# A change to a kernel

A Trainium2 kernel in raw Bass. Each change is traced through the code before it is run; then its result is given, and at the end why.

## The inputs

From the reference program:

~~~python
D_MODEL = 1024
BATCH = 1
SEQ = 256
DEPTH = 1
CHUNK = 64
D_MIX = D_MODEL
ATTN_HEADS = 8
ATTN_KV_HEADS = 2
HEAD_DIM = 64
ATTN_GROUP = ATTN_HEADS // ATTN_KV_HEADS
WINDOW = 128
WIN_CHUNKS = WINDOW // CHUNK
BAND = (WIN_CHUNKS + 1) * CHUNK
D_ATTN = ATTN_HEADS * HEAD_DIM
D_KV = ATTN_KV_HEADS * HEAD_DIM
POOL_WINDOWS = (2, 4, 8, 16)
POOL_GROUPS = len(POOL_WINDOWS)
D_POOL = D_MIX - D_ATTN
POOL_GROUP_DIM = D_POOL // POOL_GROUPS
D_IN = D_ATTN + 2 * D_KV + D_POOL
REL_BUCKETS = 32
REL_MAX_DIST = 128
PEER_KEYS = 128
PEER_EXPERTS = PEER_KEYS * PEER_KEYS
PEER_HEADS = 8
PEER_TOPK = 16
PEER_QDIM = 256
PEER_HALF = PEER_QDIM // 2
PEER_TOKEN_BLOCK = 128
EPS = 1e-6
NEG_INF = -1e30
N_HEADS = 8
HEAD_DIM_2 = D_MODEL // N_HEADS
ATTN_WIDTH = N_HEADS * HEAD_DIM_2
ROT_DIM = HEAD_DIM_2 // 4
ROPE_THETA = 500000.0
MOBA_BLOCK = 256
MOBA_TOPK = 3
Q_CHUNK = 32
LRU_WIDTH = D_MODEL
LRU_BLOCKS = 4
LRU_BLOCK_WIDTH = LRU_WIDTH // LRU_BLOCKS
CONV_WIDTH = 4
LRU_C = 8.0
def setup_inputs(seed=0):
    out = dict(first_inputs(seed))
    for name, value in second_inputs(seed + 1).items():
        if name != "x":
            out[name + "_2"] = value
    return out
def setup_inputs(seed=0):
    import zlib
    import numpy as np
    out = dict(_drawn_inputs(seed))
    spreads = {}
    factors = {'norm1_g': 3.441,
     'q_norm_g': 8.0,
     'k_norm_g': 8.0,
     'attn_sinks': 8.0,
     'pool_scale': 11.863,
     'norm2_g': 56.696,
     'b_rg_a_2': 64.0,
     'b_rg_i_2': 64.0,
     'rel_bias': 3.382,
     'attn_pre_norm_2': 6.232,
     'attn_post_norm_2': 32.027,
     'conv_b_2': 43.223,
     'mlp_pre_norm_2': 28.8,
     'mlp_post_norm_2': 33.855}
    for name, (base, spread) in spreads.items():
        noise = np.random.default_rng([zlib.crc32(name.encode()), seed]).standard_normal(out[name].shape)
        drawn = base * np.exp(spread * noise) if base else spread * noise
        out[name] = jnp.asarray(drawn.astype(out[name].dtype))
    for name, factor in factors.items():
        out[name] = (out[name] * factor).astype(out[name].dtype)
    return out
~~~

## The kernel

This version passes the check below. Parts that the changes do not touch are left out, as marked.

~~~python
import math
from contextlib import ExitStack
import numpy as np
import concourse.bass as bass
from concourse import mybir
F32 = mybir.dt.float32
F32R = mybir.dt.float32r
U32 = mybir.dt.uint32
ALU = mybir.AluOpType
ACT = mybir.ActivationFunctionType
AX = mybir.AxisListType.X
P = 128
SEQ = 256
NT = SEQ // P
D = 1024
NC_ = D // P
EPS = 1e-6
NEG = -1e30
FLT_LOW = -3.0e38
HEADS = 8
KV = 2
HD = 64
QK_COLS = (HEADS + KV) * HD
CHUNK = 64
REL_LO = -(P + P - 1)
REL_N = 384
POOL_WINDOWS = (2, 4, 8, 16)
PAD = 16
PH = 8
TOPK = 16
NKEYS = 128
SLOTS = NT * TOPK
TOPK_STAGES = 17
ROT = 32
HD2 = 128
RING = 4
SPLIT = 4
AHEAD = 3
SPLIT_FIRST = 27
GRING = 8
W_Q, W_KV, W_P, W_OUT, W_PQ = 0, 4, 6, 10, 18
W_QK2, W_XG2, W_V2, W_GATES = 34, 50, 66, 74
W_BA, W_BL, W_OUT2, W_MLP, W_END = 90, 98, 106, 114, 178
F_P, F_PQ, F_QK2, F_XG2, F_RG, F_GATES = 0, 4, 20, 36, 52, 68
F_BA, F_BL, F_UP = 84, 92, 100
C_N1, C_PS, C_AP, C_CW, C_CB, C_BA, C_BI, C_LAM, C_MP, C_END = 0, 8, 12, 20, 52, 60, 68, 76, 84, 92
def bc(ap, axis, n):
    a = ap.unsqueeze(axis)
    shape = list(a.shape)
    shape[axis] = n
    return a.broadcast_to(shape)
def build(nc, A, out):
    ctx = ExitStack()
    with ctx:
        def sb(name, shape, dt=F32):
            return ctx.enter_context(nc.sbuf_tensor(name, shape, dt))
        def sem(name):
            return ctx.enter_context(nc.semaphore(name))
        ps = ctx.enter_context(nc.psum_tensor("ps", [P, 8, 512], F32))
        def banks(b, n=1):
            return ps[:, b:b + n, :].rearrange("p b n -> p (b n)")
        ring = sb("ring", [P, RING, 1024])
        x = sb("x", [P, NT, D])
        xn = sb("xn", [P, NT, D])
        w_hl = sb("w_hl", [P, SPLIT, 2, 1024], F32R)
        xT = sb("xT", [P, 2, NC_, SEQ], F32R)
        with nc.sbuf_tensor("arena", [P, 16384], F32) as arena:
# ... lines 68 to 71 left out
        bias = sb("bias", [P, HEADS, SEQ])
        causal = sb("causal", [P, SEQ])
        prob = sb("prob", [P, 3072])
        row_gain = sb("row_gain", [P, D])
        ident = sb("ident", [P, P])
# ... lines 77 to 81 left out
        rel_sb = sb("rel_sb", [32, HEADS])
        iota16 = sb("iota16", [P, TOPK])
        ssq = sb("ssq", [P, NT])
        msq = sb("msq", [P, NT])
        root = sb("root", [P, NT])
        rinv = sb("rinv", [P, NT])
        qk_ss = sb("qk_ss", [P, 2 * 10])
# ... lines 89 to 99 left out
        def view(buf, at, *dims):
            n = math.prod(dims)
            names = " ".join(f"d{i}" for i in range(len(dims)))
            return buf[:, at:at + n].rearrange(
                f"p ({names}) -> p {names}", **{f"d{i}": v for i, v in enumerate(dims)})
# ... lines 105 to 133 left out
        def prob_group(b, g):
            if b == 0:
                return arena[:, 2560 + 512 * g:3072 + 512 * g]
            if g < 4:
                return arena[:, 2048 + 512 * g:2560 + 512 * g]
            return bias[:, 2 * g - 8:2 * g - 6, :].rearrange("p a b -> p (a b)")
# ... lines 140 to 163 left out
        rel_dram = nc.dram_tensor("rel_scratch", (HEADS, P, REL_N), F32).ap()
# ... lines 165 to 167 left out
        w_ready = [sem(f"w_ready{i}") for i in range(RING)]
        w_used, w_hi, w_lo, rgw_ld = map(sem, ("w_used", "w_hi", "w_lo", "rgw_ld"))
        const_ready = sem("const_ready")
        sq_done, ms_done, root_done, inv_done = map(sem, ("sq_done", "ms_done", "root_done", "inv_done"))
        xn_done, tr_done, xT_act, xT_dve = map(sem, ("xn_done", "tr_done", "xT_act", "xT_dve"))
        rel_mm, rel_cp = sem("rel_mm"), sem("rel_cp")
        qksq_done, v1_done, qkms, qkroot, qkinv_s, qk_scaled, qn_done = map(
            sem, ("qksq_done", "v1_done", "qkms", "qkroot", "qkinv_s", "qk_scaled", "qn_done"))
        rg_done, proj_evac, gated_evac = map(sem, ("rg_done", "proj_evac", "gated_evac"))
# ... lines 177 to 180 left out
            sem, ("s_done", "s_evac", "mx_step", "negm_done", "exp_done", "den_step", "p_done"))
        pT_done, pT_evac, pv_done, o_evac, oT_done, aT_done, aT_lo = map(
            sem, ("pT_done", "pT_evac", "pv_done", "o_evac", "oT_done", "aT_done", "aT_lo"))
        mlp_done, mix_added = sem("mlp_done"), sem("mix_added")
        spx, spa = sem("spx"), sem("spa")
        sc_done, sc_evac = sem("sc_done"), sem("sc_evac")
        tk = sem("tk")
# ... lines 188 to 197 left out
        post_step, hid_done = map(sem, ("post_step", "hid_done"))
        def hold(eng, s, value):
            eng.wait_ge(s, value)
            eng.sem_inc(passed[eng.engine], 1)
# ... lines 202 to 204 left out
        def _(sp_):
            for t in range(NT):
                sp_.dma_start(x[:, t, :], A["x"][:, t, :]).then_inc(x_ld[t], 16)
            for n in range(RING):
                sp_.dma_start(ring[:, n, :], A["weights"][n]).then_inc(w_ready[n], 16)
            groups = (W_END - RING) // RING
            with sp_.Fori(0, groups) as j:
                for s in range(RING):
                    sp_.wait_ge(w_lo, j * RING + (s + 1))
                    sp_.dma_start(ring[:, s, :], A["weights"][RING * (j + 1) + s]).then_inc(w_ready[s], 16)
            for n in range(RING * (groups + 1), W_END):
                sp_.wait_ge(w_lo, n - RING + 1)
                sp_.dma_start(ring[:, n % RING, :], A["weights"][n]).then_inc(w_ready[n % RING], 16)
        @block.gpsimd
        def _(pool):
            pool.memset(ident[:], 0.0).then_inc(const_ready, 1)
            pool.memset(zeros[:], 0.0).then_inc(const_ready, 1)
            pool.memset(causal[:], 0.0).then_inc(const_ready, 1)
            pool.iota(iota16[:], [[1, TOPK]], base=0, channel_multiplier=0,
                      allow_small_or_imprecise_dtypes=True).then_inc(const_ready, 1)
            pool.memset(pp[:, :, 0:PAD], 0.0).then_inc(const_ready, 1)
            pool.wait_ge(const_ready, 5)
            pool.affine_select(out=ident[:], in_=ident[:], compare_op=ALU.not_equal, fill=1.0, base=0,
                               pattern=[[-1, P]], channel_multiplier=1).then_inc(const_ready, 1)
            pool.affine_select(out=causal[:], in_=causal[:], compare_op=ALU.is_ge, fill=NEG, base=P,
                               pattern=[[-1, SEQ]], channel_multiplier=1).then_inc(const_ready, 1)
            def split_lo(n, i=None):
                if i is None:
                    pool.wait_ge(w_hi, n + 1)
                else:
                    hold(pool, w_hi, i * 8 + (n + 1))
                pool.tensor_tensor(w_hl[:, n % SPLIT, 1, :], ring[:, n % RING, :],
                                   w_hl[:, n % SPLIT, 0, :].bitcast(F32), ALU.subtract).then_inc(w_lo, 1)
            with pool.Fori(0, SPLIT_FIRST // 8) as i:
                for n in range(8):
                    split_lo(n, i)
            for n in range(SPLIT_FIRST // 8 * 8, SPLIT_FIRST):
                split_lo(n)
            def gather(h, c):
                n = h * SLOTS + c
                if n >= GRING:
                    pool.wait_ge(v_used, n - GRING + 1)
                pool.indirect_dma_start(uv_ring[:, n % GRING, :], None, A["peer_uv"],
                                        bass.IndirectOffsetOnAxis(idx_all[:, h, c:c + 1], 0))\
                    .then_inc(uv_ready[n % GRING], 16)
            for h in range(PH):
                pool.wait_ge(tk, (h + 1) * TOPK_STAGES)
                for c in range(SLOTS):
                    gather(h, c)
                    n = SPLIT_FIRST + c - 1
                    if h == 0 and SPLIT_FIRST <= n < W_QK2:
                        split_lo(n)
            with pool.Fori(0, (W_END - W_QK2) // 8) as i:
                for n in range(W_QK2, W_QK2 + 8):
                    split_lo(n, i)
        @block.scalar
        def _(act):
# ... lines 262 to 269 left out
            act.dma_start(subk[:], A["subkeys"]).then_inc(srow_ld, 16)
            def square_sum(t, src):
                act.activation(xn[:, t, :], src, ACT.Square, accum_out=ssq[:, t:t + 1]).then_inc(sq_done, 1)
            def square_root(r):
                act.wait_ge(ms_done, r + 1)
                act.activation(root[:], msq[:], ACT.Sqrt).then_inc(root_done, 1)
            def split_hi(n, i=None, step=8):
                def at(value, scale):
                    return value if i is None else i * scale + value
                act.wait_ge(w_ready[n % RING], at(16 * (n // RING + 1), step // RING * 16))
                if n >= SPLIT:
                    act.wait_ge(w_used, at(n - SPLIT + 1, step))
                act.activation(w_hl[:, n % SPLIT, 0, :], ring[:, n % RING, :], ACT.Identity).then_inc(w_hi, 1)
            def evac_xT(k, gain):
                for c in range(NC_):
                    if c % 2 == 0:
                        act.wait_ge(tr_done, 4 * k + c // 2 + 1)
                    i = act.activation(xT[:, 0, c, :], banks(0, 4)[:, c * SEQ:(c + 1) * SEQ], ACT.Identity,
                                       scale=1.0 if gain is None else cols[:, gain + c:gain + c + 1])
                    if c % 2:
                        i.then_inc(xT_act, 1)
            def evac_proj(f, dst, func=ACT.Identity, bias=0.0):
                return act.activation(dst, banks(f % 2)[:, 0:SEQ], func, bias=bias)
            def loop_evac(f0, n0, i, m, dst, func=ACT.Identity):
                split_hi(n0 + m + AHEAD, i)
                act.wait_ge(w_used, i * 8 + (n0 + m + 1))
                act.activation(dst, banks((f0 + m) % 2)[:, 0:SEQ], func).then_inc(proj_evac, 1)
            act.wait_ge(x_ld[0], 16)
            square_sum(0, x[:, 0, :])
            square_root(0)
            for n in range(3):
                split_hi(n)
            act.wait_ge(cols_ld, 16)
            act.wait_ge(spx, 2)
            act.activation(sp[:, 1, :], sp[:, 0, :], ACT.Exp).then_inc(spa, 1)
            evac_xT(0, C_N1)
            act.wait_ge(rel_mm, 1)
            act.copy(rel_tab[0:HEADS, :], banks(7)[0:HEADS, 0:REL_N]).then_inc(rel_cp, 1)
            act.wait_ge(rel_cp, 1)
# ... lines 309 to 332 left out
            def prob_view(t):
                k = P * (t + 1)
                return prob[:, 1024 * t:1024 * t + HEADS * k].rearrange("p (h k) -> p h k", h=HEADS)
# ... lines 336 to 346 left out
            def evac_probT(b):
                for g in range(6):
                    act.wait_ge(pT_done, 6 * b + g + 1)
                    act.copy(prob_group(b, g), banks(4 * b + g % 2)).then_inc(pT_evac, 1)
# ... lines 351 to 358 left out
            for t in range(NT):
                act.wait_ge(oT_done, t + 1)
                act.activation(yT[:, 0, 0:4, t * P:(t + 1) * P],
                               banks(t).rearrange("p (c n) -> p c n", c=4), ACT.Identity).then_inc(aT_done, 1)
            for n in range(W_OUT + AHEAD + 5, W_PQ + AHEAD):
                split_hi(n)
            for t in range(NT):
                act.wait_ge(mix_added, t + 1)
                act.activation(xn[:, t, :], x[:, t, :], ACT.Square, accum_out=ssq[:, t:t + 1]).then_inc(sq_done, 1)
            square_root(1)
            evac_xT(1, None)
            def queries(i):
                def query(m):
                    split_hi(W_PQ + 8 * i + m + AHEAD)
                    act.wait_ge(w_used, i * 8 + (W_PQ + m + 1))
                    act.activation(qpT[:, m // 2 % 2, m % 2, :], banks((F_PQ + m) % 2)[:, 0:SEQ],
                                   ACT.Identity).then_inc(proj_evac, 1)
                def scores_out(hh):
                    act.wait_ge(sc_done, i * 4 + (hh + 1))
                    act.activation(sc_all[:, i * 4 + hh, :],
                                   banks(6 + hh % 2), ACT.Identity).then_inc(sc_evac, 1)
                for m in range(8):
                    query(m)
                    if m % 2 == 0 and m:
                        scores_out(m // 2 - 1)
                scores_out(3)
            def gate_exps(h):
                act.wait_ge(tk, h * TOPK_STAGES + 10)
                if h >= 2:
                    act.wait_ge(gates_done, h - 1)
                for t in range(NT):
                    act.activation(ex[:, h % 2, t, :], best[:, t, :], ACT.Exp, bias=nbest[:, t:t + 1],
                                   accum_out=exs[:, h % 2, t:t + 1]).then_inc(ex_done, 1)
            def x2_square(t):
                act.wait_ge(x2_done, t + 1)
                act.activation(xn[:, t, :], x[:, t, :], ACT.Square, accum_out=ssq[:, t:t + 1]).then_inc(sq_done, 1)
            def pair_weights(h, p):
                n = h * SLOTS + 2 * p
                act.wait_ge(dots_done, n + 2)
                act.activation(gel[:, n:n + 2], acts[:, n:n + 2], ACT.Gelu).then_inc(gel_done, 1)
                act.wait_ge(w_done, n // 2 + 1)
                for m in (n, n + 1):
                    if m >= GRING:
                        act.wait_ge(v_used, m - GRING + 1)
                    act.activation(diag[:, m % GRING, :], ident[:], ACT.Identity,
                                   scale=wts[:, m:m + 1]).then_inc(diag_made, 1)
# ... lines 405 to 411 left out
                        gate_exps(h + 1)
                    if h == PH - 1 and p == 12:
                        x2_square(0)
            x2_square(1)
            square_root(2)
            act.dma_start(rg_w, A["rg_weights"]).then_inc(rgw_ld, 16)
            act.dma_start(rope_cos, A["rope_cos"]).then_inc(cst_ld, 16)
            act.dma_start(rope_sin, A["rope_sin"]).then_inc(cst_ld, 16)
            act.dma_start(row_gain[:], A["attn_post"].broadcast_to([P, D])).then_inc(row_ld, 16)
            evac_xT(2, C_AP)
            with act.Fori(0, 2) as i:
                for m in range(8):
                    loop_evac(F_QK2, W_QK2, i, m, projT[:, bass.ds(i * 8 + m, 1), :].rearrange("p a b -> p (a b)"))
# ... lines 425 to 450 left out
            def gate_evacs(first):
                for m in range(first, first + 8):
                    split_hi(W_GATES + m + AHEAD)
                    act.wait_ge(w_used, W_GATES + m + 1)
                    evac_proj(F_GATES + m, projT[:, 32 + m, :], ACT.Sigmoid).then_inc(proj_evac, 1)
# ... lines 456 to 464 left out
            gate_evacs(8)
            for n in range(W_BA + AHEAD, W_MLP + AHEAD):
                split_hi(n)
            act.wait_ge(w_used, W_OUT2 + 8)
            square_sum(0, banks(4, 2))
            square_sum(1, banks(6, 2))
            square_root(3)
            for t in range(NT):
                act.wait_ge(post_step, 2 * t + 2)
                act.activation(xn[:, t, :], x[:, t, :], ACT.Square, accum_out=ssq[:, t:t + 1]).then_inc(sq_done, 1)
            act.dma_start(row_gain[:], A["mlp_post"].broadcast_to([P, D])).then_inc(row_ld, 16)
            square_root(4)
            evac_xT(3, C_MP)
            def mlp_turn(i):
                for m in range(16):
                    if not isinstance(i, int):
                        split_hi(W_MLP + m + AHEAD, i, 16)
                    elif W_MLP + 16 * i + m + AHEAD < W_END:
                        split_hi(W_MLP + 16 * i + m + AHEAD)
                    if m < 8:
                        act.wait_ge(w_used, i * 16 + (W_MLP + m + 1))
                        act.activation(hid[:, m, :], banks((F_UP + m) % 2)[:, 0:SEQ], ACT.Relu).then_inc(proj_evac, 1)
            with act.Fori(0, 3) as i:
                mlp_turn(i)
            mlp_turn(3)
            act.wait_ge(mlp_done, 1)
            square_sum(0, banks(4, 2))
            square_sum(1, banks(6, 2))
            square_root(5)
            for t in range(NT):
                act.wait_ge(post_step, 4 + 2 * t + 2)
                act.dma_start(out[t], x[:, t, :]).then_inc(out_st, 16)
            act.wait_ge(out_st, 16 * NT)
        @block.vector
        def _(dve):
            def rstd(r):
                dve.wait_ge(sq_done, 2 * (r + 1))
                dve.tensor_scalar(msq[:], ssq[:], 1.0 / D, EPS, ALU.mult, ALU.add).then_inc(ms_done, 1)
                dve.wait_ge(root_done, r + 1)
                dve.reciprocal(rinv[:], root[:]).then_inc(inv_done, 1)
                dve.wait_ge(inv_done, r + 1)
            def normalised(with_gain=False):
                for t in range(NT):
                    if with_gain:
                        dve.scalar_tensor_tensor(out=xn[:, t, :], in0=x[:, t, :], scalar=rinv[:, t:t + 1],
                                                 in1=row_gain[:], op0=ALU.mult, op1=ALU.mult).then_inc(xn_done, 1)
                    else:
                        dve.tensor_scalar(xn[:, t, :], x[:, t, :], rinv[:, t:t + 1], None,
                                          ALU.mult).then_inc(xn_done, 1)
            def split_lo(pair, c, src):
                return dve.tensor_tensor(pair[:, 1, c, :], src, pair[:, 0, c, :].bitcast(F32), ALU.subtract)
            def evac_xT(k, gain):
                for c in range(NC_):
                    if c % 2 == 0:
                        dve.wait_ge(xT_act, 4 * k + c // 2 + 1)
                    src = banks(0, 4)[:, c * SEQ:(c + 1) * SEQ]
                    i = dve.scalar_tensor_tensor(out=xT[:, 1, c, :], in0=src,
                                                 scalar=1.0 if gain is None else cols[:, gain + c:gain + c + 1],
                                                 in1=xT[:, 0, c, :].bitcast(F32), op0=ALU.mult, op1=ALU.subtract)
                    if c % 2:
                        i.then_inc(xT_dve, 1)
            dve.wait_ge(x_ld[1], 16)
            dve.tensor_tensor_reduce(xn[:, 1, :], x[:, 1, :], x[:, 1, :], 1.0, 0.0, ALU.mult, ALU.add,
                                     ssq[:, 1:2]).then_inc(sq_done, 1)
            rstd(0)
            normalised()
            dve.wait_ge(cols_ld, 16)
            lam = cols[:, C_LAM:C_LAM + 8]
            count = [0]
            def chain(i):
                count[0] += 1
                i.then_inc(spx, 1)
                dve.wait_ge(spx, count[0])
            chain(dve.tensor_scalar(sp[:, 2, :], lam, -1.0, None, ALU.mult))
            dve.tensor_tensor(sp[:, 0, :], lam, sp[:, 2, :], ALU.min).then_inc(spx, 1)
            count[0] += 1
            evac_xT(0, C_N1)
            dve.wait_ge(spa, 1)
            chain(dve.tensor_scalar(sp[:, 3, :], sp[:, 1, :], 2.0, None, ALU.add))
            chain(dve.reciprocal(sp[:, 4, :], sp[:, 3, :]))
# ... lines 545 to 599 left out
            def prob_view(t):
                k = P * (t + 1)
                return prob[:, 1024 * t:1024 * t + HEADS * k].rearrange("p (h k) -> p h k", h=HEADS)
# ... lines 603 to 642 left out
            for t in range(NT):
                dve.wait_ge(aT_done, t + 1)
                dve.tensor_tensor(yT[:, 1, 0:4, t * P:(t + 1) * P], banks(t).rearrange("p (c n) -> p c n", c=4),
                                  yT[:, 0, 0:4, t * P:(t + 1) * P].bitcast(F32), ALU.subtract).then_inc(aT_lo, 1)
            dve.wait_ge(w_used, W_OUT + 8)
            for t in range(NT):
                dve.tensor_tensor(x[:, t, :], x[:, t, :], banks(4 + 2 * t, 2), ALU.add).then_inc(mix_added, 1)
            rstd(1)
            dve.wait_ge(row_ld, 16)
            normalised(with_gain=True)
            evac_xT(1, None)
            LANES = [(r, r // 2, r % 2) for r in range(4)]
            def topk_stage(h, stage):
                if stage == 0:
# ... lines 657 to 715 left out
            def topk(h):
                for stage in range(TOPK_STAGES):
                    topk_stage(h, stage)
            def make_gates(h):
                dve.wait_ge(ex_done, (h + 1) * NT)
                dve.reciprocal(exr[:, h % 2, :], exs[:, h % 2, :]).then_inc(gt_step, 1)
                dve.wait_ge(gt_step, h + 1)
                dve.tensor_tensor(gates[:, h % 2, :].rearrange("p (t k) -> p t k", t=NT), ex[:, h % 2],
                                  bc(exr[:, h % 2, :], 2, TOPK), ALU.mult).then_inc(gates_done, 1)
            def expert_dots(h, p):
                for c in (2 * p, 2 * p + 1):
                    n = h * SLOTS + c
                    u = uv_ring[:, n % GRING, 0:D]
                    dve.wait_ge(uv_ready[n % GRING], 16 * (n // GRING + 1))
                    dve.tensor_tensor_reduce(u, u, xn[:, c // TOPK, :], 1.0, 0.0, ALU.mult, ALU.add,
                                             acts[:, n:n + 1]).then_inc(dots_done, 1)
                    if h < PH - 1 and c < TOPK_STAGES:
                        topk_stage(h + 1, c)
            def pair_weights(h, p):
                n = h * SLOTS + 2 * p
                dve.wait_ge(gates_done, h + 1)
                dve.wait_ge(gel_done, n // 2 + 1)
                dve.tensor_tensor(wts[:, n:n + 2], gates[:, h % 2, 2 * p:2 * p + 2], gel[:, n:n + 2],
                                  ALU.mult).then_inc(w_done, 1)
            def add_experts(t):
                dve.wait_ge(v_used, PH * SLOTS - (NT - 1 - t) * TOPK)
                dve.tensor_tensor(x[:, t, :], x[:, t, :], banks(2 + 2 * t, 2), ALU.add).then_inc(x2_done, 1)
# ... lines 743 to 750 left out
                if h < PH - 1:
                    make_gates(h + 1)
            add_experts(1)
            rstd(2)
            normalised()
            evac_xT(2, C_AP)
            dve.wait_ge(cst_ld, 80)
            for n in range(2):
                rows = projT[0:ROT, 8 * n:8 * n + 8, :]
# ... lines 760 to 821 left out
                dve.wait_ge(merged_done, 3 * m + 2)
                split_lo(yT, m, projT[:, 32 + m, :]).then_inc(merged_done, 1)
            def post_norm(r, n):
                rstd(r)
                for t in range(NT):
                    dve.scalar_tensor_tensor(out=xn[:, t, :], in0=banks(4 + 2 * t, 2), scalar=rinv[:, t:t + 1],
                                             in1=row_gain[:], op0=ALU.mult, op1=ALU.mult).then_inc(post_step, 1)
                    dve.wait_ge(post_step, 4 * n + 2 * t + 1)
                    dve.tensor_tensor(x[:, t, :], x[:, t, :], xn[:, t, :], ALU.add).then_inc(post_step, 1)
            dve.wait_ge(row_ld, 32)
            post_norm(3, 0)
            rstd(4)
            normalised()
            evac_xT(3, C_MP)
            with dve.Fori(0, 4) as i:
                for m in range(8):
                    dve.wait_ge(proj_evac, i * 8 + (F_BA + m + 1))
                    dve.tensor_tensor(hid[:, m, :], hid[:, m, :], hid[:, m, :], ALU.mult).then_inc(hid_sq, 1)
                    dve.wait_ge(hid_sq, i * 16 + (2 * m + 1))
# ... lines 841 to 844 left out
            post_norm(5, 1)
        @block.tensor
        def _(pe):
            def transposes(k):
                for t in range(NT):
                    pe.wait_ge(xn_done, 2 * k + t + 1)
                    for c in range(NC_):
                        i = pe.transpose(banks(0, 4)[:, c * SEQ + t * P:c * SEQ + (t + 1) * P],
                                         xn[:, t, c * P:(c + 1) * P], ident[:])
                        if t == NT - 1 and c % 2 == 1:
                            i.then_inc(tr_done, 1)
            def weight(n, turn=None):
                pe.wait_ge(w_lo, n + 1 if turn is None else turn * 8 + (n + 1))
                return w_hl[:, n % SPLIT]
            def matmul3(dst, lhs, rhs, start, stop):
                pe.matmul(dst, lhs[0], rhs[0], start=start, stop=False)
                pe.matmul(dst, lhs[0], rhs[1], start=False, stop=False)
                return pe.matmul(dst, lhs[1], rhs[0], start=False, stop=stop)
            def parts(pair, *where):
                return [pair[(slice(None), k) + where] for k in range(2)]
            def product(f, n, rhs, wait, turn=None):
                w = weight(n, turn)
                wait()
                for c in range(NC_):
                    i = matmul3(banks(f % 2)[:, 0:SEQ], parts(w, slice(c * P, (c + 1) * P)), rhs(c),
                                c == 0, c == NC_ - 1)
                i.then_inc(w_used, 1)
            xTc = lambda c: parts(xT, c, slice(None))
            def fresh_xTc(k):
                def chunk(c):
                    if c % 2 == 0:
                        pe.wait_ge(xT_dve, 4 * k + c // 2 + 1)
                    return xTc(c)
                return chunk
            yTc = lambda c: parts(yT, c, slice(None))
            evacuated = lambda f, turn=None: (lambda: pe.wait_ge(
                proj_evac, f - 1 if turn is None else turn * 8 + (f - 1)))
            def row_product(n, lhs, first, last):
                w = weight(n)
                for t in range(NT):
                    for half in range(2):
                        i = matmul3(banks(4 + 2 * t + half), lhs(t), parts(w, slice(half * 512, (half + 1) * 512)),
                                    first, last)
                i.then_inc(w_used, 1)
            pe.wait_ge(const_ready, 7)
            pe.wait_ge(cst_ld, 48)
            pe.matmul(banks(7)[0:HEADS, 0:REL_N], rel_sb[:], onehot[:], start=True, stop=True).then_inc(rel_mm, 1)
            transposes(0)
            pe.wait_ge(rel_cp, 1)
            for n in range(4):
                w = weight(W_Q + n)
                for cc in range(2):
                    c = 2 * n + cc
                    if cc == 0:
                        pe.wait_ge(xT_dve, n + 1)
                    for t in range(NT):
                        i = matmul3(banks(4 + t), parts(xT, c, slice(t * P, (t + 1) * P)),
                                    parts(w, slice(cc * 512, (cc + 1) * 512)), c == 0, c == 7)
# ... lines 903 to 938 left out
            def prob_view(t):
                k = P * (t + 1)
                return prob[:, 1024 * t:1024 * t + HEADS * k].rearrange("p (h k) -> p h k", h=HEADS)
            GROUPS = [(0, 0, 0), (0, 0, 1), (1, 0, 0), (1, 0, 1), (1, 1, 0), (1, 1, 1)]
# ... lines 943 to 970 left out
            pe.wait_ge(aT_lo, 2)
            for c in range(4):
                row_product(W_OUT + 4 + c, lambda t: parts(yT, c, slice(t * P, (t + 1) * P)), False, c == 3)
            transposes(1)
            with pe.Fori(0, 2) as i:
                def key_scores(m):
                    hh, p = m // 2, m % 2
                    pe.wait_ge(proj_evac, i * 8 + (F_PQ + m + 1))
                    if hh >= 2 and p == 0:
                        pe.wait_ge(sc_evac, i * 4 + (hh - 1))
                    for t in range(NT):
                        j = pe.matmul(banks(6 + hh % 2)[:, (2 * t + p) * P:(2 * t + p + 1) * P],
                                      qpT[:, hh % 2, p, t * P:(t + 1) * P],
                                      subk[:, bass.ds(i * 8 + m, 1), :].rearrange("p a b -> p (a b)"),
                                      start=True, stop=True)
                    if p == 1:
                        j.then_inc(sc_done, 1)
# ... lines 988 to 992 left out
            def open_sums(b):
                for n in range(4):
                    j = pe.matmul(banks(b + n), zeros[:, 0:P], zeros[:], start=True, stop=False)
                return j
            def close_sums(b, count=4):
                for n in range(count):
                    j = pe.matmul(banks(b + n), zeros[:, 0:P], zeros[:], start=False, stop=True)
                return j
# ... lines 1001 to 1006 left out
                                      uv_ring[:, n % GRING, D + half * 512:D + (half + 1) * 512],
                                      start=(h == 0 and c % TOPK == 0), stop=(h == PH - 1 and c % TOPK == TOPK - 1))
                    j.then_inc(v_used, 1)
            transposes(2)
            with pe.Fori(0, 2) as i:
                for m in range(8):
                    product(F_QK2 + m, W_QK2 + m, fresh_xTc(2) if m == 0 else xTc, evacuated(F_QK2 + m, i), i)
            def swapped_rows(n):
                pe.wait_ge(proj_evac, F_QK2 + 8 * n + 8)
                if n:
                    pe.wait_ge(rope_step, 1)
                for hp in range(4):
                    i = pe.matmul(banks(4 + hp)[0:ROT], swap[:],
                                  projT[0:ROT, 8 * n + 2 * hp:8 * n + 2 * hp + 2, :].rearrange("p a b -> p (a b)"),
                                  start=True, stop=True)
                i.then_inc(swp_done, 1)
# ... lines 1023 to 1074 left out
            for c in range(NC_):
                pe.wait_ge(merged_done, 3 * c + 3)
                row_product(W_OUT2 + c, lambda t: parts(yT, c, slice(t * P, (t + 1) * P)), c == 0, c == 7)
            transposes(3)
            pe.wait_ge(gated_evac, 16)
            open_sums(4)
            with pe.Fori(0, 4) as i:
                for m in range(8):
                    product(F_UP + m, W_MLP + m, fresh_xTc(3) if m == 0 else xTc, lambda: pe.wait_ge(proj_evac, i * 8 + (F_UP + m - 17)), 2 * i)
                for m in range(8):
                    w = weight(W_MLP + 8 + m, 2 * i)
                    pe.wait_ge(hid_done, i * 8 + (m + 1))
                    for t in range(NT):
                        for half in range(2):
                            j = matmul3(banks(4 + 2 * t + half), parts(yT, m, slice(t * P, (t + 1) * P)),
                                        parts(w, slice(half * 512, (half + 1) * 512)), False, False)
                    j.then_inc(w_used, 1)
            close_sums(4).then_inc(mlp_done, 1)
def t5_buckets():
    rel = REL_LO + np.arange(REL_N)
    n = np.abs(rel)
    large = 8 + (np.log(np.maximum(n, 1).astype(np.float32) / np.float32(8)) / np.float32(math.log(16))
                 * np.float32(8)).astype(np.int32)
    return np.where(rel > 0, 16, 0) + np.where(n < 8, n, np.minimum(large, 15))
def feature_tiles(w):
    k, n = w.shape
    return w.reshape(k // P, P, n // P, P).transpose(2, 1, 0, 3).reshape(n // P, P, k)
def kernel(**inputs):
# ... lines 1103 to 1127 left out
    def column(name):
        return g[name][0].reshape(-1, P).T
# ... lines 1130 to 1163 left out
    for name, a in arrays.items():
        a = np.ascontiguousarray(a)
        feed[f"in_{name}"] = a
        aps[name] = nc.dram_tensor(f"in_{name}", a.shape, mybir.dt.from_np(a.dtype), kind="ExternalInput").ap()
    out = nc.dram_tensor("out_x", (NT, P, D), F32, kind="ExternalOutput").ap()
# ... lines 1169 to 1172 left out
~~~

## The check

Each version is built for the chip and then run in the instruction-level simulator with its race detector on. The run must end, and the outputs must be finite and agree with the reference within bounds. A version can fail by a data race, a semaphore race, a deadlock, NaN or inf, wrong values, a read of memory that it has not written, or a refusal by the build. The simulator fills memory that was never written with NaN and refuses most reads of bytes that still belong to an earlier tile.

## Change 1, to the kernel above

~~~diff
--- before.py
+++ after.py
@@ -82,7 +82,8 @@
         rel_sb = sb("rel_sb", [32, HEADS])
         iota16 = sb("iota16", [P, TOPK])
         ssq = sb("ssq", [P, NT])
-        msq = sb("msq", [P, NT])
+        root_spare = sb("root_spare", [P, 1])
+        eps_col = sb("eps_col", [P, 1])
         root = sb("root", [P, NT])
         rinv = sb("rinv", [P, NT])
         qk_ss = sb("qk_ss", [P, 2 * 10])
@@ -168,7 +169,8 @@
         w_ready = [sem(f"w_ready{i}") for i in range(RING)]
         w_used, w_hi, w_lo, rgw_ld = map(sem, ("w_used", "w_hi", "w_lo", "rgw_ld"))
         const_ready = sem("const_ready")
-        sq_done, ms_done, root_done, inv_done = map(sem, ("sq_done", "ms_done", "root_done", "inv_done"))
+        spare_set = sem("spare_set")
+        sq_done, root_done, inv_done = map(sem, ("sq_done", "root_done", "inv_done"))
         xn_done, tr_done, xT_act, xT_dve = map(sem, ("xn_done", "tr_done", "xT_act", "xT_dve"))
         rel_mm, rel_cp = sem("rel_mm"), sem("rel_cp")
         qksq_done, v1_done, qkms, qkroot, qkinv_s, qk_scaled, qn_done = map(
@@ -181,7 +183,7 @@
             sem, ("s_done", "s_evac", "mx_step", "negm_done", "exp_done", "den_step", "p_done"))
         pT_done, pT_evac, pv_done, o_evac, oT_done, aT_done, aT_lo = map(
             sem, ("pT_done", "pT_evac", "pv_done", "o_evac", "oT_done", "aT_done", "aT_lo"))
-        mlp_done, mix_added = sem("mlp_done"), sem("mix_added")
+        mix_added = sem("mix_added")
         spx, spa = sem("spx"), sem("spa")
         sc_done, sc_evac = sem("sc_done"), sem("sc_evac")
         tk = sem("tk")
@@ -220,6 +222,8 @@
             pool.memset(ident[:], 0.0).then_inc(const_ready, 1)
             pool.memset(zeros[:], 0.0).then_inc(const_ready, 1)
             pool.memset(causal[:], 0.0).then_inc(const_ready, 1)
+            pool.memset(root_spare[:], 0.0).then_inc(spare_set, 1)
+            pool.memset(eps_col[:], EPS).then_inc(spare_set, 1)
             pool.iota(iota16[:], [[1, TOPK]], base=0, channel_multiplier=0,
                       allow_small_or_imprecise_dtypes=True).then_inc(const_ready, 1)
             pool.memset(pp[:, :, 0:PAD], 0.0).then_inc(const_ready, 1)
@@ -270,9 +274,12 @@
             act.dma_start(subk[:], A["subkeys"]).then_inc(srow_ld, 16)
             def square_sum(t, src):
                 act.activation(xn[:, t, :], src, ACT.Square, accum_out=ssq[:, t:t + 1]).then_inc(sq_done, 1)
-            def square_root(r):
-                act.wait_ge(ms_done, r + 1)
-                act.activation(root[:], msq[:], ACT.Sqrt).then_inc(root_done, 1)
+            def load_root_table():
+                act.activation(root_spare[:], root_spare[:], ACT.Sqrt)
+            def square_root(r, t):
+                act.wait_ge(sq_done, 2 * r + t + 1 if r else 2)
+                act.activation(root[:, t:t + 1], ssq[:, t:t + 1], ACT.Sqrt, bias=eps_col[:],
+                               scale=1.0 / D).then_inc(root_done, 1)
             def split_hi(n, i=None, step=8):
                 def at(value, scale):
                     return value if i is None else i * scale + value
@@ -280,11 +287,12 @@
                 if n >= SPLIT:
                     act.wait_ge(w_used, at(n - SPLIT + 1, step))
                 act.activation(w_hl[:, n % SPLIT, 0, :], ring[:, n % RING, :], ACT.Identity).then_inc(w_hi, 1)
-            def evac_xT(k, gain):
-                for c in range(NC_):
+            def evac_xT(k, t, gain, chunks=range(NC_)):
+                for c in chunks:
                     if c % 2 == 0:
-                        act.wait_ge(tr_done, 4 * k + c // 2 + 1)
-                    i = act.activation(xT[:, 0, c, :], banks(0, 4)[:, c * SEQ:(c + 1) * SEQ], ACT.Identity,
+                        act.wait_ge(tr_done, 8 * k + 4 * t + c // 2 + 1)
+                    i = act.activation(xT[:, 0, c, t * P:(t + 1) * P],
+                                       banks(0, 4)[:, c * SEQ + t * P:c * SEQ + (t + 1) * P], ACT.Identity,
                                        scale=1.0 if gain is None else cols[:, gain + c:gain + c + 1])
                     if c % 2:
                         i.then_inc(xT_act, 1)
@@ -294,15 +302,19 @@
                 split_hi(n0 + m + AHEAD, i)
                 act.wait_ge(w_used, i * 8 + (n0 + m + 1))
                 act.activation(dst, banks((f0 + m) % 2)[:, 0:SEQ], func).then_inc(proj_evac, 1)
+            act.wait_ge(spare_set, 2)
+            load_root_table()
             act.wait_ge(x_ld[0], 16)
             square_sum(0, x[:, 0, :])
-            square_root(0)
+            for t in range(NT):
+                square_root(0, t)
             for n in range(3):
                 split_hi(n)
             act.wait_ge(cols_ld, 16)
             act.wait_ge(spx, 2)
             act.activation(sp[:, 1, :], sp[:, 0, :], ACT.Exp).then_inc(spa, 1)
-            evac_xT(0, C_N1)
+            for t in range(NT):
+                evac_xT(0, t, C_N1)
             act.wait_ge(rel_mm, 1)
             act.copy(rel_tab[0:HEADS, :], banks(7)[0:HEADS, 0:REL_N]).then_inc(rel_cp, 1)
             act.wait_ge(rel_cp, 1)
@@ -362,11 +374,13 @@
                                banks(t).rearrange("p (c n) -> p c n", c=4), ACT.Identity).then_inc(aT_done, 1)
             for n in range(W_OUT + AHEAD + 5, W_PQ + AHEAD):
                 split_hi(n)
+            load_root_table()
             for t in range(NT):
                 act.wait_ge(mix_added, t + 1)
                 act.activation(xn[:, t, :], x[:, t, :], ACT.Square, accum_out=ssq[:, t:t + 1]).then_inc(sq_done, 1)
-            square_root(1)
-            evac_xT(1, None)
+                square_root(1, t)
+            for t in range(NT):
+                evac_xT(1, t, None)
             def queries(i):
                 def query(m):
                     split_hi(W_PQ + 8 * i + m + AHEAD)
@@ -412,13 +426,16 @@
                         gate_exps(h + 1)
                     if h == PH - 1 and p == 12:
                         x2_square(0)
+            load_root_table()
             x2_square(1)
-            square_root(2)
+            for t in range(NT):
+                square_root(2, t)
             act.dma_start(rg_w, A["rg_weights"]).then_inc(rgw_ld, 16)
             act.dma_start(rope_cos, A["rope_cos"]).then_inc(cst_ld, 16)
             act.dma_start(rope_sin, A["rope_sin"]).then_inc(cst_ld, 16)
             act.dma_start(row_gain[:], A["attn_post"].broadcast_to([P, D])).then_inc(row_ld, 16)
-            evac_xT(2, C_AP)
+            for t in range(NT):
+                evac_xT(2, t, C_AP)
             with act.Fori(0, 2) as i:
                 for m in range(8):
                     loop_evac(F_QK2, W_QK2, i, m, projT[:, bass.ds(i * 8 + m, 1), :].rearrange("p a b -> p (a b)"))
@@ -465,16 +482,20 @@
             gate_evacs(8)
             for n in range(W_BA + AHEAD, W_MLP + AHEAD):
                 split_hi(n)
+            load_root_table()
             act.wait_ge(w_used, W_OUT2 + 8)
             square_sum(0, banks(4, 2))
             square_sum(1, banks(6, 2))
-            square_root(3)
+            for t in range(NT):
+                square_root(3, t)
             for t in range(NT):
                 act.wait_ge(post_step, 2 * t + 2)
                 act.activation(xn[:, t, :], x[:, t, :], ACT.Square, accum_out=ssq[:, t:t + 1]).then_inc(sq_done, 1)
             act.dma_start(row_gain[:], A["mlp_post"].broadcast_to([P, D])).then_inc(row_ld, 16)
-            square_root(4)
-            evac_xT(3, C_MP)
+            for t in range(NT):
+                square_root(4, t)
+            for t in range(NT):
+                evac_xT(3, t, C_MP)
             def mlp_turn(i):
                 for m in range(16):
                     if not isinstance(i, int):
@@ -487,47 +508,47 @@
             with act.Fori(0, 3) as i:
                 mlp_turn(i)
             mlp_turn(3)
-            act.wait_ge(mlp_done, 1)
+            act.wait_ge(w_used, W_END)
             square_sum(0, banks(4, 2))
             square_sum(1, banks(6, 2))
-            square_root(5)
+            for t in range(NT):
+                square_root(5, t)
             for t in range(NT):
                 act.wait_ge(post_step, 4 + 2 * t + 2)
                 act.dma_start(out[t], x[:, t, :]).then_inc(out_st, 16)
             act.wait_ge(out_st, 16 * NT)
         @block.vector
         def _(dve):
-            def rstd(r):
-                dve.wait_ge(sq_done, 2 * (r + 1))
-                dve.tensor_scalar(msq[:], ssq[:], 1.0 / D, EPS, ALU.mult, ALU.add).then_inc(ms_done, 1)
-                dve.wait_ge(root_done, r + 1)
-                dve.reciprocal(rinv[:], root[:]).then_inc(inv_done, 1)
-                dve.wait_ge(inv_done, r + 1)
-            def normalised(with_gain=False):
-                for t in range(NT):
-                    if with_gain:
-                        dve.scalar_tensor_tensor(out=xn[:, t, :], in0=x[:, t, :], scalar=rinv[:, t:t + 1],
-                                                 in1=row_gain[:], op0=ALU.mult, op1=ALU.mult).then_inc(xn_done, 1)
-                    else:
-                        dve.tensor_scalar(xn[:, t, :], x[:, t, :], rinv[:, t:t + 1], None,
-                                          ALU.mult).then_inc(xn_done, 1)
+            def rstd(r, t):
+                dve.wait_ge(root_done, 2 * r + t + 1)
+                dve.reciprocal(rinv[:, t:t + 1], root[:, t:t + 1]).then_inc(inv_done, 1)
+                dve.wait_ge(inv_done, 2 * r + t + 1)
+            def normalised(t, with_gain=False):
+                if with_gain:
+                    dve.scalar_tensor_tensor(out=xn[:, t, :], in0=x[:, t, :], scalar=rinv[:, t:t + 1],
+                                             in1=row_gain[:], op0=ALU.mult, op1=ALU.mult).then_inc(xn_done, 1)
+                else:
+                    dve.tensor_scalar(xn[:, t, :], x[:, t, :], rinv[:, t:t + 1], None,
+                                      ALU.mult).then_inc(xn_done, 1)
             def split_lo(pair, c, src):
                 return dve.tensor_tensor(pair[:, 1, c, :], src, pair[:, 0, c, :].bitcast(F32), ALU.subtract)
-            def evac_xT(k, gain):
-                for c in range(NC_):
+            def evac_xT(k, t, gain, chunks=range(NC_)):
+                for c in chunks:
                     if c % 2 == 0:
-                        dve.wait_ge(xT_act, 4 * k + c // 2 + 1)
-                    src = banks(0, 4)[:, c * SEQ:(c + 1) * SEQ]
-                    i = dve.scalar_tensor_tensor(out=xT[:, 1, c, :], in0=src,
+                        dve.wait_ge(xT_act, 8 * k + 4 * t + c // 2 + 1)
+                    src = banks(0, 4)[:, c * SEQ + t * P:c * SEQ + (t + 1) * P]
+                    i = dve.scalar_tensor_tensor(out=xT[:, 1, c, t * P:(t + 1) * P], in0=src,
                                                  scalar=1.0 if gain is None else cols[:, gain + c:gain + c + 1],
-                                                 in1=xT[:, 0, c, :].bitcast(F32), op0=ALU.mult, op1=ALU.subtract)
+                                                 in1=xT[:, 0, c, t * P:(t + 1) * P].bitcast(F32),
+                                                 op0=ALU.mult, op1=ALU.subtract)
                     if c % 2:
                         i.then_inc(xT_dve, 1)
             dve.wait_ge(x_ld[1], 16)
             dve.tensor_tensor_reduce(xn[:, 1, :], x[:, 1, :], x[:, 1, :], 1.0, 0.0, ALU.mult, ALU.add,
                                      ssq[:, 1:2]).then_inc(sq_done, 1)
-            rstd(0)
-            normalised()
+            for t in range(NT):
+                rstd(0, t)
+                normalised(t)
             dve.wait_ge(cols_ld, 16)
             lam = cols[:, C_LAM:C_LAM + 8]
             count = [0]
@@ -538,7 +559,8 @@
             chain(dve.tensor_scalar(sp[:, 2, :], lam, -1.0, None, ALU.mult))
             dve.tensor_tensor(sp[:, 0, :], lam, sp[:, 2, :], ALU.min).then_inc(spx, 1)
             count[0] += 1
-            evac_xT(0, C_N1)
+            for t in range(NT):
+                evac_xT(0, t, C_N1)
             dve.wait_ge(spa, 1)
             chain(dve.tensor_scalar(sp[:, 3, :], sp[:, 1, :], 2.0, None, ALU.add))
             chain(dve.reciprocal(sp[:, 4, :], sp[:, 3, :]))
@@ -647,10 +669,12 @@
             dve.wait_ge(w_used, W_OUT + 8)
             for t in range(NT):
                 dve.tensor_tensor(x[:, t, :], x[:, t, :], banks(4 + 2 * t, 2), ALU.add).then_inc(mix_added, 1)
-            rstd(1)
             dve.wait_ge(row_ld, 16)
-            normalised(with_gain=True)
-            evac_xT(1, None)
+            for t in range(NT):
+                rstd(1, t)
+                normalised(t, with_gain=True)
+            for t in range(NT):
+                evac_xT(1, t, None)
             LANES = [(r, r // 2, r % 2) for r in range(4)]
             def topk_stage(h, stage):
                 if stage == 0:
@@ -751,9 +775,11 @@
                 if h < PH - 1:
                     make_gates(h + 1)
             add_experts(1)
-            rstd(2)
-            normalised()
-            evac_xT(2, C_AP)
+            for t in range(NT):
+                rstd(2, t)
+                normalised(t)
+            for t in range(NT):
+                evac_xT(2, t, C_AP)
             dve.wait_ge(cst_ld, 80)
             for n in range(2):
                 rows = projT[0:ROT, 8 * n:8 * n + 8, :]
@@ -822,17 +848,19 @@
                 dve.wait_ge(merged_done, 3 * m + 2)
                 split_lo(yT, m, projT[:, 32 + m, :]).then_inc(merged_done, 1)
             def post_norm(r, n):
-                rstd(r)
                 for t in range(NT):
+                    rstd(r, t)
                     dve.scalar_tensor_tensor(out=xn[:, t, :], in0=banks(4 + 2 * t, 2), scalar=rinv[:, t:t + 1],
                                              in1=row_gain[:], op0=ALU.mult, op1=ALU.mult).then_inc(post_step, 1)
                     dve.wait_ge(post_step, 4 * n + 2 * t + 1)
                     dve.tensor_tensor(x[:, t, :], x[:, t, :], xn[:, t, :], ALU.add).then_inc(post_step, 1)
             dve.wait_ge(row_ld, 32)
             post_norm(3, 0)
-            rstd(4)
-            normalised()
-            evac_xT(3, C_MP)
+            for t in range(NT):
+                rstd(4, t)
+                normalised(t)
+            for t in range(NT):
+                evac_xT(3, t, C_MP)
             with dve.Fori(0, 4) as i:
                 for m in range(8):
                     dve.wait_ge(proj_evac, i * 8 + (F_BA + m + 1))
@@ -845,14 +873,13 @@
             post_norm(5, 1)
         @block.tensor
         def _(pe):
-            def transposes(k):
-                for t in range(NT):
-                    pe.wait_ge(xn_done, 2 * k + t + 1)
-                    for c in range(NC_):
-                        i = pe.transpose(banks(0, 4)[:, c * SEQ + t * P:c * SEQ + (t + 1) * P],
-                                         xn[:, t, c * P:(c + 1) * P], ident[:])
-                        if t == NT - 1 and c % 2 == 1:
-                            i.then_inc(tr_done, 1)
+            def transposes(k, t):
+                pe.wait_ge(xn_done, 2 * k + t + 1)
+                for c in range(NC_):
+                    i = pe.transpose(banks(0, 4)[:, c * SEQ + t * P:c * SEQ + (t + 1) * P],
+                                     xn[:, t, c * P:(c + 1) * P], ident[:])
+                    if c % 2 == 1:
+                        i.then_inc(tr_done, 1)
             def weight(n, turn=None):
                 pe.wait_ge(w_lo, n + 1 if turn is None else turn * 8 + (n + 1))
                 return w_hl[:, n % SPLIT]
@@ -873,7 +900,7 @@
             def fresh_xTc(k):
                 def chunk(c):
                     if c % 2 == 0:
-                        pe.wait_ge(xT_dve, 4 * k + c // 2 + 1)
+                        pe.wait_ge(xT_dve, 8 * k + 4 + c // 2 + 1)
                     return xTc(c)
                 return chunk
             yTc = lambda c: parts(yT, c, slice(None))
@@ -889,14 +916,15 @@
             pe.wait_ge(const_ready, 7)
             pe.wait_ge(cst_ld, 48)
             pe.matmul(banks(7)[0:HEADS, 0:REL_N], rel_sb[:], onehot[:], start=True, stop=True).then_inc(rel_mm, 1)
-            transposes(0)
+            for t in range(NT):
+                transposes(0, t)
             pe.wait_ge(rel_cp, 1)
             for n in range(4):
                 w = weight(W_Q + n)
                 for cc in range(2):
                     c = 2 * n + cc
                     if cc == 0:
-                        pe.wait_ge(xT_dve, n + 1)
+                        pe.wait_ge(xT_dve, 4 + n + 1)
                     for t in range(NT):
                         i = matmul3(banks(4 + t), parts(xT, c, slice(t * P, (t + 1) * P)),
                                     parts(w, slice(cc * 512, (cc + 1) * 512)), c == 0, c == 7)
@@ -971,7 +999,8 @@
             pe.wait_ge(aT_lo, 2)
             for c in range(4):
                 row_product(W_OUT + 4 + c, lambda t: parts(yT, c, slice(t * P, (t + 1) * P)), False, c == 3)
-            transposes(1)
+            for t in range(NT):
+                transposes(1, t)
             with pe.Fori(0, 2) as i:
                 def key_scores(m):
                     hh, p = m // 2, m % 2
@@ -1007,7 +1036,8 @@
                                       uv_ring[:, n % GRING, D + half * 512:D + (half + 1) * 512],
                                       start=(h == 0 and c % TOPK == 0), stop=(h == PH - 1 and c % TOPK == TOPK - 1))
                     j.then_inc(v_used, 1)
-            transposes(2)
+            for t in range(NT):
+                transposes(2, t)
             with pe.Fori(0, 2) as i:
                 for m in range(8):
                     product(F_QK2 + m, W_QK2 + m, fresh_xTc(2) if m == 0 else xTc, evacuated(F_QK2 + m, i), i)
@@ -1075,21 +1105,23 @@
             for c in range(NC_):
                 pe.wait_ge(merged_done, 3 * c + 3)
                 row_product(W_OUT2 + c, lambda t: parts(yT, c, slice(t * P, (t + 1) * P)), c == 0, c == 7)
-            transposes(3)
+            for t in range(NT):
+                transposes(3, t)
             pe.wait_ge(gated_evac, 16)
-            open_sums(4)
-            with pe.Fori(0, 4) as i:
+            for i in range(4):
                 for m in range(8):
-                    product(F_UP + m, W_MLP + m, fresh_xTc(3) if m == 0 else xTc, lambda: pe.wait_ge(proj_evac, i * 8 + (F_UP + m - 17)), 2 * i)
+                    turn = W_MLP + 16 * i
+                    product(F_UP + m, turn + m, fresh_xTc(3) if i == 0 and m == 0 else xTc,
+                            lambda: pe.wait_ge(proj_evac, 8 * i + F_UP + m - 17))
                 for m in range(8):
-                    w = weight(W_MLP + 8 + m, 2 * i)
-                    pe.wait_ge(hid_done, i * 8 + (m + 1))
+                    w = weight(turn + 8 + m)
+                    pe.wait_ge(hid_done, 8 * i + m + 1)
                     for t in range(NT):
                         for half in range(2):
                             j = matmul3(banks(4 + 2 * t + half), parts(yT, m, slice(t * P, (t + 1) * P)),
-                                        parts(w, slice(half * 512, (half + 1) * 512)), False, False)
+                                        parts(w, slice(half * 512, (half + 1) * 512)),
+                                        i == 0 and m == 0, i == 3 and m == 7)
                     j.then_inc(w_used, 1)
-            close_sums(4).then_inc(mlp_done, 1)
 def t5_buckets():
     rel = REL_LO + np.arange(REL_N)
     n = np.abs(rel)
~~~

### Trace

1. The hunks in order.
- `msq` goes; `root_spare` and `eps_col`, [P,1] each, arrive.
- `ms_done` and `mlp_done` go; `spare_set` arrives.
- Pool gains two memsets.
- ACT gains `load_root_table`; `square_root(r, t)` computes sqrt(ssq/D + eps) per column.
- `evac_xT` on ACT and DVE works per token half t, with 8 `xT_act`, `xT_dve` and `tr_done` counts per round k.
- `rstd`, `normalised` and `transposes` are per t.
- PE waits on `xT_dve` move to 8k+4+...
- The MLP loop on PE is unrolled, `open_sums(4)` and `close_sums(4)` go there, and ACT waits `w_used >= W_END`.

2. New tiles. Are they written before use? Pool writes both, each with `.then_inc(spare_set, 1)`, and ACT has `act.wait_ge(spare_set, 2)` before `load_root_table()`. Value 2 needs both memsets. The bias operand is a [P,1] fp32 SBUF column, which the Trainium skill's ScalarE page allows. Space shrinks or grows by bytes only: 8 bytes of `msq` out, 8 in.

3. Does `root_spare`, read and written in place four times, race with itself on ACT? The writes carry no increment. After the first load, `square_sum(0, ...)` increments `sq_done`, and `square_root(0, 0)` waits for 2, which needs that increment and the DVE one. ACT is strict FIFO, so this also covers the earlier load. The second load is followed by Square and a wait for 3; the third by `x2_square(1)` and a wait for 6; the fourth by sums and waits for 7 and 8. Each next read has its predecessor complete.

4. `sq_done` values. Round 0: both roots wait 2, one increment from each engine, so both columns exist. Round 1: t=0 Square brings 3 and the root waits 2+0+1=3; t=1 gives 4. Round 2: 5 and 6. Round 5: 11 and 12. After round 0 only ACT increments, in order. `root_done` and `inv_done` reach 2r+t+1 in the same order as the waits. No wait can be met by the wrong increment.

5. Buffers `root`, `rinv`, `ssq`, `xn`. In round 1, `root_done` 3 releases DVE to write `xn[:, 0, :]` while ACT squares into `xn[:, 1, :]`; the halves are disjoint. In round 3 both roots follow both sums, so DVE reads banks 4-5 only after ACT left banks 4-7. ACT then rewrites `xn[:, 0, :]` only after `post_step` 2, whose add has read it. Round 4 roots follow both squares. These hold.

6. MLP on PE. i=0: `turn`=114, `product` reads weights 114..121 and then 122..129; i=3 ends with 162+15=177, and `w_used` becomes 178=`W_END`. The wait on `proj_evac` is 8i+100+m-17, as before. Each bank 4..7 has its own start at i=0, m=0 (first of the three matmuls) and stop at i=3, m=7. Without `open_sums`, the first start clears bits in a whole bank that belongs to one group, so nothing is lost. Banks 4-7 are free: `transposes(3, 0)` waits `xn_done` 7, issued after `post_norm(3, 0)` read them. `act.wait_ge(w_used, W_END)` covers the last matmul, because PE completes in order. The lambdas run at once, so `i` and `turn` are current.

7. `tr_done` and `xT_dve` counts. PE gives 4 increments per half. ACT at k=1, t=0, c=0 waits 9; t=1, c=6 waits 8+4+3+1=16, the last of the round. PE readers wait 8k+4+c//2+1, the t=1 increment, and DVE's t=0 write came earlier in its FIFO. Every count can be met; no cycle appears.

8. Is a bank complete when ACT reads it? Source is `banks(0, 4)[:, c * SEQ + t * P:...]`. A bank holds 512 fp32, so bank 0 holds c=0,t=0 (0-127), c=0,t=1 (128-255), c=1,t=0 (256-383) and c=1,t=1 (384-511). Both token halves share each of banks 0-3. The old code incremented `tr_done` only at `t == NT - 1 and c % 2 == 1`, when all four pieces of a bank were there.

9. Now the first trip at k=1. PE does `transposes(1, 0)`: c=0, c=1, `tr_done` 9. ACT, at `act.wait_ge(tr_done, 9)`, may start reading bank 0, columns 0-127, across 128 partitions. PE goes on to c=7 (`tr_done` 12), then waits only `xn_done >= 4`, and writes bank 0, columns 128-255. Could `xn_done` 4 be held until ACT has left the bank? DVE raises it in `normalised(1, ...)`, after `root_done` 4. ACT issues that root before `evac_xT(1, 0, None)`. So it does not depend on any evacuation. DVE itself starts `evac_xT` only after both `normalised` calls. No wait on `xT_act` or `xT_dve` stands in `transposes(1, 1)`.

10. So ACT's reads of bank 0 (t=0, c=0 and 1) and PE's writes to bank 0 (t=1) are unordered, in all four quadrants. The byte ranges are disjoint, but the Trainium skill's PSUM page says that a collision is by bank and quadrant: a TensorE write with a ScalarE read raises `PSUM_COLLISION` even at disjoint columns. The same holds for banks 1-3 and for k=0, 2 and 3; at k=0 `xn_done` 2 likewise waits on no evacuation.

11. Is there a second one? DVE waits `xT_act` 8k+1 for bank 0, t=0, then reads c=0 and 1 there. ACT proceeds through banks 1-3 at t=0 and returns to bank 0 at t=1, waiting only `tr_done` 8k+5. PE's t=1 writes also have no order against DVE's reads. In the old code ACT left a bank for good in the round before `xT_act` released DVE. Here ACT comes back, with nothing on `xT_dve`. Reads against reads of two engines count as collisions too.

12. Left out: exponentials, kernel, prob_transposes, softmax and topk_stage, partly; they do not stand between these waits.

13. Weighing. Counts, new operands and the accumulation flags hold. The fault met first is the PSUM bank conflict in the round 0 transposes against ACT's `evac_xT(0, 0, C_N1)`, repeated in each later round. The only doubt is whether the detector judges by bank or by bytes; by bytes the halves are disjoint and the values would be right. The forecast is a data race of the bank-conflict kind.

Verdict before the run: it fails with a data race (chance of passing: 23 in 100).

### Result

The version failed with a data race.

~~~text
PsumBankConflict: PSUM bank conflict (core 0): Activation READ(ps) and the earlier PE WRITE(ps) both use PSUM bank 0, partitions 0-31, and nothing orders them: the earlier instruction is PE instruction #11 and engine Activation is only synchronized with PE instructions through #3.
Prior Instruction I-5292 :  PE Matmult out=[dt.float32@ps_set+384:[[4096, 128], [1, 128]]] in=[dt.float32@ident_set:[[128, 128], [1, 128]], dt.float32@xn_set+1152:[[2048, 128], [1, 128]]] start_tensor_calc=True stop_tensor_calc=True is_transpose=True tile_size=(128, 128) tile_position=(0, 0)  update:S[tr_done]++1
Current Instruction I-1300 : ACT Activation wait:S[tr_done]>=1 out=[dt.float32r@xT_set:[[4096, 128], [1, 128]]] in=[dt.float32@ps_set:[[4096, 128], [1, 128]], 0, dt.float32@cols_set:[[92, 128], [1, 1]], 0] func=ActivationFunctionType.Identity 
~~~

## Trying a fix

Steps 8 to 10 found this fault and step 11 its Activation-against-DVE twin. The message confirms them: `ps_set+384` is the t=1, c=1 transpose, PE instruction #11, in bank 0; I-1300 reads columns 0-127 after `tr_done` 1, which orders PE only through #3. Each token half needs banks of its own, released whole.

~~~diff
--- before.py
+++ after.py
@@ -290,8 +290,8 @@
             def evac_xT(k, t, gain, chunks=range(NC_)):
                 for c in chunks:
-                    if c % 2 == 0:
-                        act.wait_ge(tr_done, 8 * k + 4 * t + c // 2 + 1)
+                    if c % 4 == 0:
+                        act.wait_ge(tr_done, 8 * k + 4 * t + c // 2 + 2)
                     i = act.activation(xT[:, 0, c, t * P:(t + 1) * P],
-                                       banks(0, 4)[:, c * SEQ + t * P:c * SEQ + (t + 1) * P], ACT.Identity,
+                                       banks(2 * t, 2)[:, c * P:(c + 1) * P], ACT.Identity,
                                        scale=1.0 if gain is None else cols[:, gain + c:gain + c + 1])
                     if c % 2:
@@ -535,7 +535,7 @@
             def evac_xT(k, t, gain, chunks=range(NC_)):
                 for c in chunks:
-                    if c % 2 == 0:
-                        dve.wait_ge(xT_act, 8 * k + 4 * t + c // 2 + 1)
-                    src = banks(0, 4)[:, c * SEQ + t * P:c * SEQ + (t + 1) * P]
+                    if c % 4 == 0:
+                        dve.wait_ge(xT_act, 8 * k + 4 * t + c // 2 + 2)
+                    src = banks(2 * t, 2)[:, c * P:(c + 1) * P]
                     i = dve.scalar_tensor_tensor(out=xT[:, 1, c, t * P:(t + 1) * P], in0=src,
                                                  scalar=1.0 if gain is None else cols[:, gain + c:gain + c + 1],
@@ -877,5 +877,5 @@
                 pe.wait_ge(xn_done, 2 * k + t + 1)
                 for c in range(NC_):
-                    i = pe.transpose(banks(0, 4)[:, c * SEQ + t * P:c * SEQ + (t + 1) * P],
+                    i = pe.transpose(banks(2 * t, 2)[:, c * P:(c + 1) * P],
                                      xn[:, t, c * P:(c + 1) * P], ident[:])
                     if c % 2 == 1:
~~~

Half t now fills banks 2t and 2t+1, four chunks each. Waits at c=0 and c=4 reach counts 2 and 4 of the half, so PE, then ACT, has left a bank before the next engine reads it. `fresh_xTc` starts bank 0 only after count 8k+5, when DVE has finished the first half. Increments stay at eight per round. The remaining risk lies in left-out users of banks 0-3 and in later parts of the change that this stop hid. Chance of passing: 83 in 100.

The patched version passed the check.

The run confirms that separate bank pairs and the waits at c=0 and c=4 remove the conflict in the simulator, and that no fault behind it stops the check; the patched version was not run on a chip. The patch cures the fault and keeps the token halves. Inside a half, ACT and DVE now wait for four chunks instead of two. The sentence "Each token half needs banks of its own, released whole" says too much: waits that order every access of two engines to a shared bank would keep the rule too. No run tested its parts singly, such as the DVE wait.

## Why change 1 failed

The rule comes from the Trainium skill's PSUM page: two engines on one bank and quadrant must be ordered, whatever the columns. Before the change, `if t == NT - 1 and c % 2 == 1` released a bank only once all four pieces were in it, so PE had no write left to make there when ACT began.

A chip is at risk too: by the page an overlap raises `PSUM_COLLISION` and the ScalarE read mostly returns wrong data. Whether these two overlap in time on a chip was not tried.

The trace in hindsight. Steps 8 to 10 decided it and hold: the bank map, then the missing wait between ACT's t=0 reads and PE's t=1 writes. The run settles step 13's doubt, "whether the detector judges by bank or by bytes": the two accesses share no bytes, and the detector still refused them.

Step 11's second fault, ACT returning to bank 0 while DVE may read it, was not reached by the failing run. The patched version lacks it: ACT reads c=0 to 3 of bank 2t, and DVE's wait at c=0 counts both `xT_act` increments of those four chunks before DVE reads that bank. The other token half lies in other banks, so PE's t=1 writes avoid DVE's t=0 reads likewise.

To carry over. When a change makes a PSUM hand-over finer (per token half here), map each piece to its bank and quadrants. Check that the count the consumer waits for covers the producer's last write there, or that each later write waits until the consumer has left. Also check that an engine that returns to a bank another engine has been released to read is ordered against that read by a wait.
